# A change to a kernel

A Trainium2 kernel in raw Bass. Each change is traced through the code before it is run; then its result is given, and at the end why.

## The inputs

From the reference program:

~~~python
D_MODEL = 1024
BATCH = 1
SEQ = 256
DEPTH = 2
DEC_BATCH = 8
DEC_SEQ = 1
PAST_LEN = 2048
PAGE_SIZE = 128
N_HEADS = 4
HEAD_DIM = 64
GROUP_W = N_HEADS * HEAD_DIM
A_Q_LORA = 256
A_KV_LORA = 128
A_NOPE = 64
A_ROPE = 32
A_V = HEAD_DIM
ROPE_THETA = 10000.0
B_PATTERNS = ((128, 1), (512, 4), (2048, 16))
B_WIN_MAX = 2048
C_DK = HEAD_DIM
C_DV = HEAD_DIM
D_DK = 128
D_DV = HEAD_DIM
CHUNK = 64
Q_BLOCK = 128
D_FF = 2816
EPS = 1e-6
NEG_BIG = -1e30
MLA_SCALE = 1.0 / math.sqrt(A_NOPE + A_ROPE)
B_SCALE = 1.0 / math.sqrt(HEAD_DIM)
IN_WIDTHS = (A_Q_LORA, A_KV_LORA, A_ROPE,
             GROUP_W, GROUP_W, GROUP_W,
             N_HEADS * C_DK, N_HEADS * C_DK, N_HEADS * C_DV, N_HEADS, N_HEADS, N_HEADS * C_DV,
             N_HEADS * D_DK, N_HEADS * D_DK, N_HEADS * D_DV, N_HEADS * D_DV)
N_IN = sum(IN_WIDTHS)
kernel_name = 'hybrid_mla_dilated_mlstm_hgrn2_step'
~~~

The reference program's inputs, by name, type and shape:

~~~text
x_prompt: float32 [1, 256, 1024]
x_sample: float32 [8, 1, 1024]
cache_mla_latent: float32 [2, 160, 128, 128]
cache_mla_krope: float32 [2, 160, 128, 32]
cache_swa_k: float32 [2, 8, 2048, 4, 64]
cache_swa_v: float32 [2, 8, 2048, 4, 64]
state_mlstm_C: float32 [2, 8, 4, 64, 64]
state_mlstm_n: float32 [2, 8, 4, 64]
state_mlstm_m: float32 [2, 8, 4]
state_hgrn_S: float32 [2, 8, 4, 128, 64]
page_table: int32 [8, 16]
g_ffn1: float32 [2, 1024]
w1_gate: float32 [2, 1024, 2816]
w1_up: float32 [2, 1024, 2816]
w1_down: float32 [2, 2816, 1024]
g_mix: float32 [2, 1024]
w_in: float32 [2, 1024, 3752]
a_gq: float32 [2, 256]
a_wuq: float32 [2, 256, 384]
a_gqn: float32 [2, 64]
a_gqr: float32 [2, 32]
a_gkv: float32 [2, 128]
a_gkr: float32 [2, 32]
a_wukv: float32 [2, 128, 512]
a_gkn: float32 [2, 64]
b_gq: float32 [2, 64]
b_gk: float32 [2, 64]
c_bi: float32 [2, 4]
c_bf: float32 [2, 4]
c_gout: float32 [2, 256]
d_lb_logits: float32 [2, 512]
d_gout: float32 [2, 256]
w_out: float32 [2, 1024, 1024]
g_ffn2: float32 [2, 1024]
w2_gate: float32 [2, 1024, 2816]
w2_up: float32 [2, 1024, 2816]
w2_down: float32 [2, 2816, 1024]
~~~

## The kernel

This version passes the check below. Parts that the changes do not touch are left out, as marked.

~~~python
import concourse.bass as bass
from concourse import mybir
from contextlib import ExitStack
D_MODEL, SEQ, DEPTH, DEC, PAST, PAGE = 1024, 256, 2, 8, 2048, 128
H, HD, GW = 4, 64, 256
QL, KVL, NOPE, ROPE, DK = 256, 128, 64, 32, 128
D_FF, EPS = 2816, 1e-6
PATTERNS = ((128, 1), (512, 4), (2048, 16))
P = 128
NT = SEQ + DEC
KC = D_MODEL // P
FT = D_FF // P
BLK = 3
ROWS = (P, P, DEC)
QKW = NOPE + ROPE
PAGES = PAST // PAGE
NPAT = len(PATTERNS)
# ... lines 18 to 25 left out
SLABS = [(0, W_B, CQ), (BQ, 2 * GW, BQ), (BV, GW, BV), (MQ, 2 * GW, MQ), (MV, GW + 2 * H, MV),
# ... lines 27 to 32 left out
RING = 3
# ... lines 34 to 51 left out
K_SIN = K_COS + BLK * ROPE // 2
K_N = K_SIN + BLK * ROPE // 2
X_MQ, X_MK, X_MV, X_DI, X_CO, X_DG, X_QD, X_F, X_K, X_I, X_LF = 0, 64, 128, 192, 256, 320, 384, 512, 640, 768, 769
X_N = 770
A_SCALE, B_SCALE, M_SCALE, D_SCALE = (NOPE + ROPE) ** -0.5, HD ** -0.5, HD ** -0.5, DK ** -0.5
# ... lines 57 to 63 stand in the diff
N_SCRATCH = 11
CREDIT = 2
OUT_CREDIT = 3
RMAX = bass.bass_isa.ReduceOp.max
def tickets():
    out = []
    for n, (_, _, col) in enumerate(SLABS):
# ... lines 71 to 79 left out
def build(nc, t):
    f32 = mybir.dt.float32
    ACT, ALU, AX = mybir.ActivationFunctionType, mybir.AluOpType, mybir.AxisListType
    MUL, ADD, SUB, MAX, MIN = ALU.mult, ALU.add, ALU.subtract, ALU.max, ALU.min
    ctx = ExitStack()
    with ctx:
# ... lines 86 to 88 left out
        def sem(name):
            if name not in made:
                made[name] = ctx.enter_context(nc.semaphore(name))
            return made[name]
# ... lines 93 to 96 left out
        TM = sb("TM", [P, BLK, TMW])
# ... lines 98 to 116 left out
        sg = sb("sg", [P, 2, NT])
        st = sb("st", [P, 3 * 12])
        rs = sb("rs", [P, 3 * 12])
        rp = sb("rp", [P, 4, BLK * H * ROPE // 2])
# ... lines 121 to 135 left out
        sst = sb("sst", [P, 10])
        decs = sb("decs", [P, 5, (PAGES + 1) * H])
        SB = sb("SB", [P, DEC, NPAT, H])
        jq = sb("jq", [P, 2 * 16 + 3 * 32])
        nst = sb("nst", [P, 16])
        red = sb("red", [P, 2 * HD + 1])
# ... lines 142 to 144 left out
        U = sb("U", [P, 8968])
        def cut(buf, at, *shape):
            n = 1
            for d in shape:
                n *= d
            v = buf[:, at:at + n]
            if len(shape) == 1:
                return v
            names = "abcd"[:len(shape)]
            return v.rearrange("p (" + " ".join(names) + ") -> p " + " ".join(names), **dict(zip(names[1:], shape[1:])))
        actf = act_T[:, :, :].rearrange("p f t -> p (f t)")
# ... lines 156 to 185 left out
        SM = cut(U, 7168, 3, H, DK)
        sqo = cut(U, 3072, 2, 2 * H, HD)
        QD = cut(actf, 0, H, NT)
        FD = cut(actf, H * NT, H, NT)
        KD = cut(actf, 2 * H * NT, H, NT)
        E1 = cut(actf, 3 * H * NT, H, NT)
        D1 = cut(actf, 4 * H * NT, H, NT)
        E1g = cut(actf, 3 * H * NT, BLK, 2 * GW)
        E1v = cut(actf, 3 * H * NT, H, SEQ)
# ... lines 195 to 207 stand in the diff
        Qbc = cut(U, 6144, DEC, GW)
        SI = cut(U, 8192, X_N)
        KB = cut(hf, 0, K_SLOTS, NPAT, GW)
        qm = cut(hf, 0, DEC, GW)
        prod = cut(actf, 3072, NPAT, GW)
        dtmp = bsum[:, 0:2, :, :].rearrange("p a b h -> p a (b h)")
        lsum = mxs[:, 0, :]
        STC = cut(actf, 0, 16, HD)
        STD = cut(actf, 1024, 32, HD)
        OUTER = cut(actf, 3072, 32, HD)
        ps = [ctx.enter_context(nc.psum_tensor(f"bank{i}", [P, 512], f32)) for i in range(8)]
        def bank(i, rows, *shape):
            return cut(ps[i], 0, *shape)[0:rows]
        ident = cst[:, K_ID:K_ID + P]
        Lmask = cut(cst, K_LV, len(LEVELS) - 1, P)
# ... lines 223 to 236 stand in the diff
            eng.wait_ge(loaded[n % RING], (l * (LAYER_SLABS // RING) + more + (n // RING + 1)) * 32)
        def settled(eng):
            eng.sem_inc(sem("settled"), 1)
        block = ctx.enter_context(nc.Block())
        @block.sync
        def _(sp):
            sp.dma_start(pages[:, :], t["page_table"]).then_inc(sem("page_table_loaded"), 16)
            for b in range(2):
                sp.dma_start(xin[:, b, :], t["x_prompt"][0, b * P:(b + 1) * P, :]).then_inc(sem("x_loaded"), 16)
            sp.dma_start(xin[0:DEC, 2, :], t["x_sample"].rearrange("b s d -> (b s) d")).then_inc(sem("x_loaded"), 16)
            for dst, name in ((cst, "constants"), (gcols, "g_col"), (lbx, "lb_col"), (cbias, "c_bias")):
                sp.dma_start(dst[:], t[name]).then_inc(sem("constants_loaded"), 16)
            def ffn(l, f, n0):
                gate, up, down = (t[f"w{f + 1}_{x}"][bass.ds(l, 1)].rearrange("a (c p) n -> p (a c) n", p=P)
                                  for x in ("gate", "up", "down"))
                def gate_up(j, n):
                    dst = ring[:, n % RING, :].rearrange("p (g c n) -> p g c n", g=2, c=KC)
                    sp.dma_start(dst[:, 0], gate[:, :, bass.ds(j * (2 * P), 2 * P)]).then_inc(loaded[n % RING], 16)
                    sp.dma_start(dst[:, 1], up[:, :, bass.ds(j * (2 * P), 2 * P)]).then_inc(loaded[n % RING], 16)
                def down_tile(m, n):
                    dst = ring[:, n % RING, 0:FT * P].rearrange("p (c n) -> p c n", c=FT)
# ... lines 258 to 261 left out
                for j in range(RING):
                    if f == 0:
                        sp.wait_ge(sem("stream_out"), outs + j - 2)
                    else:
                        sp.wait_ge(sem("stream_out"), outs - KC + (OUT_SLABS[j][0] + OUT_SLABS[j][1]))
                    gate_up(j, n0 + j)
                with sp.Fori(1, NG // RING) as i:
                    for r in range(RING):
                        sp.wait_ge(sem("gate_up_out"), tiles + i * (2 * RING) + (2 * r + 2 - 2 * RING))
                        gate_up(i * RING + r, n0 + r)
                for j in range(NG // RING * RING, NG):
                    sp.wait_ge(sem("gate_up_out"), tiles + 2 * (j - RING + 1))
                    gate_up(j, n0 + j)
                for m in range(ND):
                    if m < RING:
                        sp.wait_ge(sem("gate_up_out"), tiles + 2 * (NG + m - RING + 1))
                    else:
                        sp.wait_ge(sem("stream_out"), outs + (m - RING + 1))
                    down_tile(m, n0 + NG + m)
            with sp.Fori(0, DEPTH) as l:
                ffn(l, 0, 0)
                w_in = t["w_in"][bass.ds(l, 1)].rearrange("a (c p) n -> p (a c) n", p=P)
                w_out = t["w_out"][bass.ds(l, 1)].rearrange("a (c p) n -> p (a c) n", p=P)
                def halves(src, c, w, n):
                    dst = ring[:, n % RING, 0:KC * w].rearrange("p (c n) -> p c n", c=KC)
                    for k in range(0, KC, KC // 2):
                        sp.dma_start(dst[:, k:k + KC // 2], src[:, k:k + KC // 2, c:c + w]).then_inc(loaded[n % RING], 16)
                def sample_pages(b, cache, dst, done):
                    src = t[cache][bass.ds(l, 1)].rearrange("a g p c -> p (a g) c")
                    settled(sp)
                    with sp.Fori(0, PAGES) as i:
                        page = sp.value_load(pages[0:1, bass.ds(i + b * PAGES, 1)], min_val=0, max_val=src.shape[1] - 1)
                        sp.dma_start(dst[:, bass.ds(i, 1), :], src[:, bass.ds(page, 1), :]).then_inc(done, 16)
                sp.wait_ge(sem("page_table_loaded"), 16)
                for i, (c, w, _) in enumerate(SLABS):
                    if i < RING:
                        sp.wait_ge(sem("stream_out"), l * (3 * KC) + (KC - RING + i + 1 + OUT_CREDIT))
                    else:
                        sp.wait_ge(sem("w_in_out"), l * NTK + ends[i - RING])
                    halves(w_in, c, w, FFN_SLABS + i)
# ... lines 302 to 331 stand in the diff
            sp.dma_start(t["y_sample"].rearrange("b s d -> (b s) d"), xin[0:DEC, 2, :]).then_inc(sem("y_stored"), 16)
            sp.wait_ge(sem("y_stored"), 32)
        @block.gpsimd
        def _(pool):
# ... lines 336 to 339 left out
            def shift(l, f):
                n = (PAST - 1) * GW
                for b in range(DEC // 2):
                    pool.wait_ge(sem("ffn_tiles"), l * (2 * FT) + (f * FT + 5 * b + 1 + CREDIT))
                    for x in ("k", "v"):
                        src = t[f"cache_swa_{x}"][bass.ds(l, 1)].rearrange("a b t w -> (a b) (t w)")
                        dst = t[f"s_swa_{x}"][bass.ds(l, 1)].rearrange("a b t w -> (a b) (t w)")
                        i = f * (DEC // 2) + b
# ... lines 348 to 353 stand in the diff
                pool.dma_start(wuq[:, :, :], t["a_wuq"][bass.ds(l, 1)].rearrange("a (c p) n -> p (a c) n", p=P))\
                    .then_inc(sem("small_loaded"), 16)
                pool.dma_start(wukv[:, :, :], t["a_wukv"][bass.ds(l, 1)].rearrange("a p (h n) -> p (a h) n", h=H))\
# ... lines 357 to 359 left out
                for name, c, w in (("mla_latent", CKV, KVL), ("mla_krope", CKR, ROPE), ("swa_k", BK, GW), ("swa_v", BV, GW)):
                    pool.dma_start(t["p_" + name][bass.ds(l, 1)].rearrange("a (b p) w -> p (a b) w", p=P),
                                   TM[:, 0:2, c:c + w]).then_inc(sem("rows_stored"), 16)
                    dst = t["s_" + name][bass.ds(l, 1)]
                    if name[0:3] == "mla":
                        dst = dst.rearrange("a b w -> (a b) w")
                    else:
                        dst = dst[:, :, PAST - 1:PAST, :].rearrange("a b t w -> (a b) (t w)")
                    pool.dma_start(dst, TM[0:DEC, 2, c:c + w]).then_inc(sem("rows_stored"), 16)
                pool.wait_ge(sem("mlstm_state"), l + 1)
                pool.dma_start(t["p_mlstm_C"][bass.ds(l, 1)].rearrange("a h k v -> k (a h) v"), CGS[0:HD, :, 0:HD])\
                    .then_inc(sem("prompt_states_stored"), 16)
                pool.dma_start(t["p_mlstm_n"][bass.ds(l, 1)].rearrange("a h k -> k (a h)").unsqueeze(2),
                               CGS[0:HD, :, HD:HD + 1], allow_slow_non_contiguous=True).then_inc(sem("prompt_states_stored"), 16)
                pool.dma_start(t["p_mlstm_m"][bass.ds(l, 1)].rearrange("a (h o) -> (a h) o", o=1),
                               CG[0:H, 7, SEQ - 1:SEQ]).then_inc(sem("prompt_states_stored"), 16)
                pool.wait_ge(sem("hgrn_state"), l + 1)
                pool.dma_start(t["p_hgrn_S"][bass.ds(l, 1)].rearrange("a h k v -> k (a h) v"), DGS)\
                    .then_inc(sem("prompt_states_stored"), 16)
                scr = t["scratch"][bass.ds(l, 1)].rearrange("a b h x -> (a b) h x")
                for g in range(4):
                    pool.dma_start(scr[:, :, g * HD:(g + 1) * HD],
                                   TM[0:DEC, 2, MQ + g * GW:MQ + (g + 1) * GW].rearrange("b (h d) -> b h d", h=H))\
                        .then_inc(sem("scratch_stored"), 16)
                for x, c in ((X_CO, GATE), (X_DG, GATE + GW)):
                    pool.dma_start(scr[:, :, x:x + HD], TM[0:DEC, 2, c:c + GW].rearrange("b (h d) -> b h d", h=H))\
                        .then_inc(sem("scratch_stored"), 16)
                for g in range(3):
                    pool.dma_start(scr[:, :, X_QD + g * DK:X_QD + (g + 1) * DK], SM[0:DEC, g])\
                        .then_inc(sem("scratch_stored"), 16)
                for g in range(2):
                    pool.dma_start(scr[:, :, X_I + g:X_I + g + 1], gTs[:, g, :].unsqueeze(2), allow_slow_non_contiguous=True)\
                        .then_inc(sem("scratch_stored"), 16)
                def rotary_keys(b):
                    kropes = t["cache_mla_krope"][bass.ds(l, 1)].rearrange("a g p c -> p (a g) c")
# ... lines 395 to 401 stand in the diff
                pool.wait_ge(sem("prompt_states_stored"), (l + 1) * 16 * N_PSTATE)
# ... lines 403 to 424 stand in the diff
                    pool.dma_start(t["s_mlstm_C"][bass.ds(l, 1)].rearrange(
                        "a b h k v -> (a b h) k v")[:, 16 * j:16 * j + 16, :], STC[rows]).then_inc(sem("sample_states_stored"), 16)
                    pool.dma_start(t["s_mlstm_n"][bass.ds(l, 1)].rearrange(
                        "a b h k -> (a b h) k")[:, 16 * j:16 * j + 16], nst[rows]).then_inc(sem("sample_states_stored"), 16)
                    pool.dma_start(t["s_hgrn_S"][bass.ds(l, 1)].rearrange(
# ... lines 430 to 435 stand in the diff
                    .then_inc(sem("window_max_all"), 1)
                pool.wait_ge(sem("mixer_done"), l + 1)
# ... lines 438 to 440 left out
            pool.wait_ge(sem("prompt_states_stored"), DEPTH * N_PSTATE * 16)
            pool.wait_ge(sem("sample_states_stored"), DEPTH * N_SSTATE * 16)
        @block.scalar
        def _(act):
# ... lines 445 to 447 left out
            act.activation(lbs[:, :, 0:H], lbs[:, :, H:2 * H], ACT.Exp).then_inc(sem("lb_exp"), 1)
# ... lines 449 to 460 left out
            def ffn(l, f):
                with act.Fori(0, FT // 2) as j:
                    for q in range(2):
                        act.wait_ge(sem("gate_up_out"), l * (2 * FT) + j * 2 + (f * FT + q + 1))
                        act.activation(sg[:, q, :], bank(2 * q, P, NT), ACT.Exp, scale=-1.0).then_inc(sem("gate_exp"), 1)
            def copy_out(l, first, last):
                for k in range(first, last):
                    n, kind, i = TICKETS[k]
                    act.wait_ge(sem("w_in_out"), l * NTK + (k + 1))
                    if kind == "rows":
                        w = GW if n == 4 else SLABS[n][1]
                        dst, src = TM[0:ROWS[i], i, SLABS[n][2]:SLABS[n][2] + w], bank(k % 4, ROWS[i], w)
                    elif kind == "gate":
                        dst, src = sg[0:H, i, :], bank(k % 4, H, NT)
                    else:
                        dst, src = (QD if n == 6 else FD)[:, i, :], bank(k % 4, P, NT)
# ... lines 477 to 483 left out
            with act.Fori(0, DEPTH) as l:
# ... lines 485 to 521 left out
                for j in range(4):
                    rows = slice(32 * j, 32 * j + 32)
# ... lines 524 to 555 left out
                act.activation(emt[:, :, :], gT[:, 2:4, :], ACT.Exp, scale=-1.0).then_inc(sem("mweights_exp"), 1)
                act.wait_ge(sem("forget_bounded"), l + 1)
                act.activation(E1[:, :, :], FD[:, :, :], ACT.Exp, scale=-1.0)
                act.activation(D1[:, :, :], QD[:, :, :], ACT.Exp, scale=-1.0).then_inc(sem("dgates_exp"), 1)
                act.wait_ge(sem("forget_ready"), l + 1)
                act.activation(D1[:, :, :], FD[:, :, :], ACT.Ln).then_inc(sem("forget_log"), 1)
                for i, half in enumerate(LEVELS):
                    act.wait_ge(sem("level_diff"), l * len(LEVELS) + (i + 1))
                    if half > 1:
                        dv, ev = (v.rearrange("p h (n r s) -> p (h n) r s", r=2, s=half) for v in (D1v, E1v))
                        act.activation(ev[:, :, 0, :], dv[:, :, 0, :], ACT.Exp, scale=-1.0)
                        act.activation(ev[:, :, 1, :], dv[:, :, 1, :], ACT.Exp).then_inc(sem("level_exp"), 1)
                    else:
                        act.activation(E1v, D1v, ACT.Exp)
                        act.activation(E2[:, :, :], D1v, ACT.Exp, scale=-1.0).then_inc(sem("level_exp"), 1)
# ... lines 571 to 579 left out
                last.then_inc(sem("end_copied"), 1)
                act.wait_ge(sem("squares3"), l + 1)
                inverse_roots(rs, st, [(0, 16, HD)]).then_inc(sem("roots3"), 1)
# ... lines 583 to 588 stand in the diff
                copy_pages(0, 0)
                for b in range(DEC):
                    for c in range(4):
# ... lines 592 to 595 left out
                        if c == 2:
                            act.wait_ge(sem("kr_turned"), l * DEC + (b + 1))
                            act.copy(krT, bank(2, P, 4 * P)).then_inc(sem("kr_copied"), 1)
                        for g in range(4 * c, 4 * c + 4):
                            n = (l * DEC + b) * PAGES + g
                            act.wait_ge(sem("page_out"), n + 1)
                            act.activation(SQ[:, g % 4, :], bank(4 + g % 4, P, GW), ACT.Square).then_inc(sem("page_squared"), 1)
                    act.wait_ge(sem("page_taken"), (l * DEC + b + 1) * PAGES)
# ... lines 604 to 609 stand in the diff
                last.then_inc(sem("oA_copied"), 1)
                for i in range(4):
                    act.wait_ge(sem("q_spread"), l * 4 + (i + 1))
                    last = act.copy(Qbc[:, 2 * i:2 * i + 2, :], bank(i, P, 2, GW))
                last.then_inc(sem("q_spread_copied"), 1)
# ... lines 615 to 622 stand in the diff
                for g in range(2):
                    for h in range(H):
                        src = cut(ps[4 + g], 0, DEC, H)[0:HD, :, h]
                        last = act.copy(o_T[HD * (h % 2):HD * (h % 2) + HD, 4 + 2 * g + h // 2, SEQ:NT], src)
                last.then_inc(sem("states_copied"), 1)
                act.wait_ge(sem("window_shifted_max"), l + 1)
# ... lines 629 to 635 stand in the diff
                for g in range(2):
                    i = 2 * b + g
# ... lines 638 to 640 left out
        def _(dve):
            dve.memset(sqx[:, :], 0.0).then_inc(sem("ffn_tiles"), CREDIT)
            dve.memset(ssum[:, :], 0.0).then_inc(sem("stream_added"), CREDIT)
            dve.memset(sst[:, :], 0.0).then_inc(sem("stream_out"), OUT_CREDIT)
# ... lines 645 to 647 left out
            dve.tensor_tensor(lbs[:, :, H:2 * H], lbx[:, :, :], rep(lbt[:, 0, :], 1, DEPTH), SUB).then_inc(sem("lb_shifted"), 1)
# ... lines 649 to 673 left out
                                             MUL, MUL).then_inc(sem("h_ready"), 1)
# ... lines 675 to 791 left out
                    .then_inc(sem("qk_final"), 1)
# ... lines 793 to 820 left out
                dve.tensor_tensor(CG[r, 7, T], CG[r, 5, T], CG[r, 3, T], ADD).then_inc(sem("mgates_ready"), 1)
# ... lines 822 to 929 left out
            def context(l, b):
# ... lines 931 to 939 left out
                dve.tensor_tensor(ctxT[:, :, SEQ + b], t1, t0, MUL).then_inc(sem("ctx_done"), 1)
            def latent_samples(l):
                for b in range(DEC):
# ... lines 943 to 957 left out
                    dve.tensor_reduce(lmx[:, 0, :], SA[:, 0:K].rearrange("p (g h) -> p h g", h=H), AX.X, MAX)\
# ... lines 959 to 961 left out
                    dve.tensor_tensor(lmx[:, 2, :], lmx[:, 1, :], new, MAX)
                    dve.drain()
                    dve.tensor_tensor(SA[:, K:], new, lmx[:, 2, :], SUB)
                    sv = SA[:, 0:K].rearrange("p (g h) -> p g h", h=H)
                    dve.tensor_tensor(sv, sv, rep(lmx[:, 2, :], 1, PAGES), SUB).then_inc(sem("latent_shifted"), 1)
# ... lines 967 to 972 stand in the diff
                dve.tensor_tensor(qm[s], rep(TM[s, 2, BQ:BQ + GW], 1, DEC), rep(ident[s, 0:DEC], 2, GW), MUL)
                dve.tensor_tensor(prod[s, 0, :], TM[s, 2, BQ:BQ + GW], TM[s, 2, BK:BK + GW], MUL)
                dve.drain()
                dve.tensor_reduce(nst1[:, 1, :], prod[s, 0, :].rearrange("p (h d) -> p h d", h=H), AX.X, ADD)
                dve.drain()
# ... lines 978 to 1021 stand in the diff
                dve.tensor_copy(HS[:, 1, :], ps[5][r, HD + 1:2 * HD + 1])
                dve.drain()
                dve.scalar_tensor_tensor(sst[r, 4:5], sst[r, 4:5], -1.0, sst[r, 4:5], MUL, MAX)
                dve.drain()
                dve.tensor_tensor(sst[r, 4:5], sst[r, 4:5], sst[r, 9:10], MAX)
                dve.drain()
                dve.reciprocal(sst[r, 4:5], sst[r, 4:5])
                dve.drain()
                dve.tensor_scalar(HS[:, 0, :], ps[5][r, 0:HD], sst[r, 4:5], None, MUL)
# ... lines 1031 to 1040 left out
            def windows(l):
                dve.wait_ge(sem("q_spread_copied"), l + 1)
                settled(dve)
                for b in range(DEC):
                    slot = b % K_SLOTS
                    dve.drain()
                    dve.wait_ge(k_loaded[slot], (l * (DEC // K_SLOTS) + (b // K_SLOTS + 1)) * 16 * NPAT)
                    dve.tensor_tensor(prod, KB[:, slot], rep(Qbc[:, b, :], 1, NPAT), MUL).then_inc(sem("window_products"), 1)
# ... lines 1049 to 1109 left out
        def _(pe):
            def turn(out, src, rows):
                return pe.transpose(out, src, ident[0:rows, 0:rows])
# ... lines 1113 to 1123 left out
                pe.wait_ge(sem("h_ready"), l * (3 * KC) + (2 * f + 1) * KC)
# ... lines 1125 to 1193 left out
                pe.wait_ge(sem("qk_final"), l + 1)
# ... lines 1195 to 1248 left out
                pe.wait_ge(sem("mgates_ready"), l + 1)
# ... lines 1250 to 1319 left out
            def values(l, b):
                pe.wait_ge(sem("latent_summed"), l * DEC + (b + 1))
                if b:
                    pe.wait_ge(sem("ctx_done"), l * DEC + b)
                for g in range(PAGES):
                    pe.matmul(ps[3][:, 128:132], lat(b)[:, g, :], PA[:, g * H:(g + 1) * H],
                              start=(g == 0), stop=(g == PAGES - 1))
                pe.matmul(ps[3][:, 132:136], ones[:, 0:P], lsum[:, :], start=True, stop=True).then_inc(sem("ctx_out"), 1)
            def latent_samples(l):
# ... lines 1329 to 1335 stand in the diff
                        pe.wait_ge(sem("lat_copied"), l * (DEC * 4) + (c - 1))
                    for g in range(4):
                        last = turn(bank(c % 2, P, 4, P)[:, g, :], lat(b)[:, 4 * c + g, :], P)
                    last.then_inc(sem("lat_turned"), 1)
                def rotary_scores(b):
                    pe.wait_ge(sem("kr_copied"), l * DEC + (b + 1))
                    if b:
                        pe.wait_ge(sem("ctx_done"), l * DEC + b)
                    for j in range(4):
                        last = pe.matmul(cut(ps[3], 16 * j, 4, H), krT[:, j * P:(j + 1) * P], qrb[:, b], start=True, stop=True)
                    last.then_inc(sem("kr_scores"), 1)
                turn_pages(0, 0)
                for b in range(DEC):
                    for c in range(4):
                        if c < 3:
                            turn_pages(b, c + 1)
# ... lines 1352 to 1360 stand in the diff
                            n = (l * DEC + b) * PAGES + g
                            if b or g >= 4:
# ... lines 1363 to 1370 left out
                pe.wait_ge(sem("ctx_done"), (l + 1) * DEC)
# ... lines 1372 to 1375 left out
            def samples(l):
                s = slice(0, DEC)
# ... lines 1378 to 1381 left out
                pe.matmul(bank(6, P, DEC, H), ones[s, 0:P], nsm[:, 1], start=True, stop=True)
                for g in range(2):
# ... lines 1384 to 1390 stand in the diff
                settled(pe)
                for g in range(2):
                    last = turn(bank(4 + g, HD, 32), HS[:, g, :], 32)
# ... lines 1394 to 1396 left out
                pe.wait_ge(sem("window_v_loaded"), (l + 1) * DEC * NPAT * 16)
# ... lines 1398 to 1404 left out
            def w_out(l):
                pe.wait_ge(sem("states_copied"), l + 1)
                pe.wait_ge(sem("mixer_done"), l + 1)
                for i, (m0, k) in enumerate(OUT_SLABS):
# ... lines 1409 to 1411 left out
                    for m in range(m0, m0 + k):
                        pe.wait_ge(sem("stream_added"), l * (3 * KC) + (KC + m + 1))
# ... lines 1414 to 1421 left out
                pe.wait_ge(sem("h_ready"), l * (3 * KC) + 2 * KC)
# ... lines 1423 to 1481 left out
def kernel(**x):
# ... lines 1483 to 1511 left out
    t["scratch"] = nc.dram_tensor("scratch", (DEPTH, DEC, H, X_N), f32, kind="Internal").ap()
# ... lines 1513 to 1525 left out
~~~

## The check

Each version is built for the chip and then run in the instruction-level simulator with its race detector on. The run must end, and the outputs must be finite and agree with the reference within bounds. A version can fail by a data race, a semaphore race, a deadlock, NaN or inf, wrong values, a read of memory that it has not written, or a refusal by the build. The simulator fills memory that was never written with NaN and refuses most reads of bytes that still belong to an earlier tile. The race detector takes semaphore waits and drains, with what follows from them, as order. Queue order serves between TensorE's matmuls and transposes, except in the row-tile case below; on another engine it does not order a compute instruction's write after an earlier compute instruction's read, whatever the distance. It also counts as data races, when nothing orders them, two engines on one PSUM bank and 32-partition quadrant, reads included; two matmuls from different row tiles of one tiling mode into one bank and quadrant; and two Pool instructions in which different Q7 cores both read or both write the same 16 partitions, the cores being counted from each operand's start partition. A wait on an engine's compute instruction covers its earlier compute instructions. Most reads of SBUF or PSUM bytes last written under another tensor's name are refused, padding included.

## Change 1, to the kernel above

~~~diff
--- before.py
+++ after.py
@@ -57,7 +57,8 @@
 X_MIN = -43.0
 RING_LAT = 2 * RING
 K_SLOTS = 2
-KR_SP = 4
+KR_EARLY = 3
+KR_SP = 6
 N_STORE = 8
 N_PSTATE = 4
 N_SSTATE = 3 * 4 + 1
@@ -195,13 +196,13 @@
         D1v = cut(actf, 4 * H * NT, H, SEQ)
         CG = cut(hf, 0, KC, NT)
         latU = cut(U, 0, DEC - RING_LAT, PAGES, KVL)
-        kr = cut(U, 4096, DEC, PAGES * ROPE)
-        krT = cut(actf, 5120, 4 * P)
+        krU = cut(U, 4096, DEC - KR_EARLY, PAGES * ROPE)
+        krT = cut(U, 7680, 4 * P)
         def lat(b):
             if b >= RING_LAT:
                 return latU[:, b - RING_LAT]
             return cut(ring[:, (FFN_SLABS + len(SLABS) + b // 2) % RING, :], (b % 2) * PAGES * KVL, PAGES, KVL)
-        SQ = cut(actf, 4096, 4, GW)
+        SQ = cut(U, 6656, 4, GW)
         latT = cut(hf, 0, PAGES, P)
         num, rsk, SA, PA, ssq = (decs[:, i, :] for i in range(5))
         VB = cut(U, 0, DEC, NPAT, GW)
@@ -223,14 +224,18 @@
         selh = cut(cst, K_SELH, H, P)
         cos = cut(cst, K_COS, BLK, ROPE // 2)
         sin = cut(cst, K_SIN, BLK, ROPE // 2)
+        def kr(b):
+            if b >= KR_EARLY:
+                return krU[:, b - KR_EARLY]
+            return (cut(actf, FT * NT - PAGES * ROPE, PAGES * ROPE), rp[:, :, :].rearrange("p a n -> p (a n)")[:, 0:PAGES * ROPE],
+                    sg[:, :, :].rearrange("p a n -> p (a n)")[:, 0:PAGES * ROPE])[b]
         def rotary(b):
-            return kr[:, b, :].rearrange("p (g c) -> p g c", g=PAGES)
+            return kr(b).rearrange("p (g c) -> p g c", g=PAGES)
         def rep(ap, at, n):
             shape = list(ap.shape)
             return ap.unsqueeze(at).broadcast_to(shape[:at] + [n] + shape[at:])
         loaded = [sem(f"slot_loaded_{i}") for i in range(RING)]
-        lat_loaded = [sem(f"latent_loaded_{b}") for b in range(DEC)]
-        kr_loaded = [sem(f"rotary_keys_loaded_{b}") for b in range(DEC)]
+        pages_loaded = [sem(f"pages_loaded_{b}") for b in range(DEC)]
         k_loaded = [sem(f"window_k_loaded_{i}") for i in range(K_SLOTS)]
         ends = [max(i for i, k in enumerate(TICKETS) if k[0] == n) + 1 for n in range(len(SLABS))]
         def slab_arrived(eng, l, n, more=0):
@@ -302,30 +307,46 @@
                 for b in range(RING_LAT):
                     if b % 2 == 0:
                         sp.wait_ge(sem("w_in_out"), l * NTK + ends[len(SLABS) - RING + b // 2])
-                    sample_pages(b, "cache_mla_latent", lat(b), lat_loaded[b])
+                    sample_pages(b, "cache_mla_latent", lat(b), pages_loaded[b])
+                sp.wait_ge(sem("h_ready"), l * (3 * KC) + 2 * KC)
+                sp.wait_ge(sem("qk_final"), l + 1)
+                sp.wait_ge(sem("mgates_ready"), l + 1)
+                for b in range(KR_EARLY):
+                    sample_pages(b, "cache_mla_krope", rotary(b), pages_loaded[b])
                 sp.wait_ge(sem("mixed_turned"), (l + 1) * 4)
                 sp.wait_ge(sem("scratch_stored"), (l + 1) * 16 * N_SCRATCH)
                 sp.wait_ge(sem("prompt_states_stored"), (l + 1) * 16 * N_PSTATE)
-                for b in range(KR_SP):
-                    sample_pages(b, "cache_mla_krope", rotary(b), kr_loaded[b])
+                scr = t["scratch"][bass.ds(l, 1)].rearrange("a b h x -> (a b) h x")
+                for b in range(KR_EARLY, KR_SP):
+                    sample_pages(b, "cache_mla_krope", rotary(b), pages_loaded[b])
+                    if b > KR_EARLY:
+                        continue
+                    for j in range(4):
+                        rows = slice(32 * j, 32 * j + 32)
+                        for dst, src in ((SI[rows, :], scr.rearrange("b h x -> (b h) x")),
+                                         (STC[rows], t["state_mlstm_C"][bass.ds(l, 1)].rearrange(
+                                             "a b h k v -> (a b h) k v")[:, 16 * j:16 * j + 16, :]),
+                                         (nst[rows], t["state_mlstm_n"][bass.ds(l, 1)].rearrange(
+                                             "a b h k -> (a b h) k")[:, 16 * j:16 * j + 16]),
+                                         (sst[rows, 0:1], t["state_mlstm_m"][bass.ds(l, 1)].rearrange(
+                                             "a b (h o) -> (a b h) o", o=1)),
+                                         (STD[rows], t["state_hgrn_S"][bass.ds(l, 1)].rearrange(
+                                             "a b h k v -> (a b h) k v")[:, 32 * j:32 * j + 32, :])):
+                            sp.dma_start(dst, src).then_inc(sem("state_loaded"), 16)
                 for b in range(RING_LAT, DEC):
-                    sample_pages(b, "cache_mla_latent", lat(b), lat_loaded[b])
+                    sample_pages(b, "cache_mla_latent", lat(b), pages_loaded[b])
                 for i, (m, k) in enumerate(OUT_SLABS):
                     sp.wait_ge(sem("ctx_out"), l * DEC + (2 * i + 2))
                     halves(w_out, m * P, k * P, FFN_SLABS + len(SLABS) + i)
-                def window(x, b, dst, done):
-                    src = t[f"cache_swa_{x}"][bass.ds(l, 1)].rearrange("a b t w -> (a b) t w")
-                    for i, (w, d) in enumerate(PATTERNS):
-                        sp.dma_start(dst[:, i, :], src[b, PAST - w:PAST - w + (w // d - 1) * d + 1:d, :]).then_inc(done, 16)
-                sp.wait_ge(sem("ctx_done"), (l + 1) * DEC)
-                for b in range(DEC):
-                    window("v", b, VB[:, b], sem("window_v_loaded"))
+                cache = t["cache_swa_k"][bass.ds(l, 1)].rearrange("a b t w -> (a b) t w")
                 for b in range(DEC):
                     if b == 0:
                         sp.wait_ge(sem("q_spread"), (l + 1) * 4)
                     if b >= K_SLOTS:
                         sp.wait_ge(sem("window_products"), l * DEC + (b - K_SLOTS + 1))
-                    window("k", b, KB[:, b % K_SLOTS], k_loaded[b % K_SLOTS])
+                    for i, (w, d) in enumerate(PATTERNS):
+                        sp.dma_start(KB[:, b % K_SLOTS, i, :], cache[b, PAST - w:PAST - w + (w // d - 1) * d + 1:d, :])\
+                            .then_inc(k_loaded[b % K_SLOTS], 16)
                 ffn(l, 1, FFN_SLABS + MIX_SLABS)
             sp.wait_ge(sem("y_turned"), 6)
             sp.dma_start(t["y_prompt"][0].rearrange("(b p) d -> p b d", p=P), xin[:, 0:2, :]).then_inc(sem("y_stored"), 16)
@@ -348,6 +369,33 @@
                         pool.dma_start(dst[i:i + 1, 0:n].rearrange("a (q n) -> (a q) n", q=64),
                                        src[i:i + 1, GW:GW + n].rearrange("a (q n) -> (a q) n", q=64))\
                             .then_inc(sem("window_shifted"), 16)
+            qd, fd, kd = (jq[:, 32 + 32 * g:64 + 32 * g] for g in range(3))
+            q, k = jq[:, 0:16], jq[:, 16:32]
+            def state_d(l):
+                pool.drain()
+                pool.wait_ge(sem("state_m"), l + 1)
+                pool.tensor_tensor(OUTER, rep(kd, 2, HD), rep(SI[:, X_DI:X_DI + HD], 1, 32), MUL)
+                pool.tensor_tensor(STD, STD, rep(fd, 2, HD), MUL)
+                pool.drain()
+                pool.tensor_tensor(STD, STD, OUTER, ADD)
+                pool.drain()
+                pool.tensor_tensor(OUTER, STD, rep(qd, 2, HD), MUL).then_inc(sem("state_d_products"), 1)
+            def state_c(l):
+                pool.drain()
+                pool.wait_ge(sem("state_exp"), l + 1)
+                pool.tensor_scalar(k, k, sst[:, 8:9], M_SCALE, MUL, MUL)
+                pool.tensor_scalar(cut(actf, 0, 1024), cut(actf, 0, 1024), sst[:, 7:8], None, MUL)
+                pool.tensor_scalar(nst[:, :], nst[:, :], sst[:, 7:8], None, MUL)
+                pool.drain()
+                pool.wait_ge(sem("state_d_summed"), l + 1)
+                O16 = OUTER[:, 0:16, :]
+                pool.tensor_tensor(O16, rep(k, 2, HD), rep(SI[:, X_MV:X_MV + HD], 1, 16), MUL)
+                pool.tensor_tensor(nst[:, :], nst[:, :], k, ADD)
+                pool.drain()
+                pool.tensor_tensor(STC, STC, O16, ADD)
+                pool.tensor_tensor(k, nst[:, :], q, MUL)
+                pool.drain()
+                pool.tensor_tensor(O16, STC, rep(q, 2, HD), MUL).then_inc(sem("states_updated"), 1)
             with pool.Fori(0, DEPTH) as l:
                 pool.dma_start(gains[:, :], t["gains"][bass.ds(l, 1)].rearrange("a n -> (a n)").partition_broadcast(P))\
                     .then_inc(sem("small_loaded"), 16)
@@ -395,7 +443,7 @@
                     settled(pool)
                     with pool.Fori(0, PAGES) as i:
                         page = pool.value_load(pages[0:1, bass.ds(i + b * PAGES, 1)], min_val=0, max_val=kropes.shape[1] - 1)
-                        pool.dma_start(rotary(b)[:, bass.ds(i, 1), :], kropes[:, bass.ds(page, 1), :]).then_inc(kr_loaded[b], 16)
+                        pool.dma_start(rotary(b)[:, bass.ds(i, 1), :], kropes[:, bass.ds(page, 1), :]).then_inc(pages_loaded[b], 16)
                 pool.wait_ge(sem("page_table_loaded"), 16)
                 pool.wait_ge(sem("mixed_turned"), (l + 1) * 4)
                 pool.wait_ge(sem("scratch_stored"), (l + 1) * 16 * N_SCRATCH)
@@ -403,22 +451,20 @@
                 for b in range(DEC):
                     if b + KR_SP < DEC:
                         rotary_keys(b + KR_SP)
+                    pool.drain()
                     pool.wait_ge(sem("latent_max"), l * DEC + b + 1)
                     settled(pool)
                     pool.partition_all_reduce(lmx[:, 1, :], lmx[:, 0, :], P, RMAX).then_inc(sem("latent_max_all"), 1)
+                    if b == 2:
+                        state_d(l)
+                    if b == 4:
+                        state_c(l)
                 pool.wait_ge(sem("ctx_done"), (l + 1) * DEC)
-                pool.wait_ge(sem("scratch_stored"), (l + 1) * 16 * N_SCRATCH)
-                for j in range(4):
-                    rows = slice(32 * j, 32 * j + 32)
-                    pool.dma_start(SI[rows, :], scr.rearrange("b h x -> (b h) x")).then_inc(sem("state_loaded"), 16)
-                    pool.dma_start(STC[rows], t["state_mlstm_C"][bass.ds(l, 1)].rearrange(
-                        "a b h k v -> (a b h) k v")[:, 16 * j:16 * j + 16, :]).then_inc(sem("state_loaded"), 16)
-                    pool.dma_start(nst[rows], t["state_mlstm_n"][bass.ds(l, 1)].rearrange(
-                        "a b h k -> (a b h) k")[:, 16 * j:16 * j + 16]).then_inc(sem("state_loaded"), 16)
-                    pool.dma_start(sst[rows, 0:1], t["state_mlstm_m"][bass.ds(l, 1)].rearrange(
-                        "a b (h o) -> (a b h) o", o=1)).then_inc(sem("state_loaded"), 16)
-                    pool.dma_start(STD[rows], t["state_hgrn_S"][bass.ds(l, 1)].rearrange(
-                        "a b h k v -> (a b h) k v")[:, 32 * j:32 * j + 32, :]).then_inc(sem("state_loaded"), 16)
+                cache = t["cache_swa_v"][bass.ds(l, 1)].rearrange("a b t w -> (a b) t w")
+                for b in range(DEC):
+                    for i, (w, d) in enumerate(PATTERNS):
+                        pool.dma_start(VB[:, b, i, :], cache[b, PAST - w:PAST - w + (w // d - 1) * d + 1:d, :])\
+                            .then_inc(sem("window_v_loaded"), 16)
                 pool.wait_ge(sem("states_updated"), l + 1)
                 for j in range(4):
                     rows = slice(32 * j, 32 * j + 32)
@@ -430,6 +476,7 @@
                         "a b h k v -> (a b h) k v")[:, 32 * j:32 * j + 32, :], STD[rows]).then_inc(sem("sample_states_stored"), 16)
                 pool.dma_start(t["s_mlstm_m"][bass.ds(l, 1)].rearrange("a b (h o) -> (a b h) o", o=1),
                                sst[0:32, 3:4]).then_inc(sem("sample_states_stored"), 16)
+                pool.drain()
                 pool.wait_ge(sem("window_max"), l + 1)
                 settled(pool)
                 pool.partition_all_reduce(wmx[:, 2, :], wmx[:, 0, :], P, RMAX)\
@@ -583,6 +630,8 @@
                 for i in range(4):
                     act.wait_ge(sem("mixed_out"), l * 4 + (i + 1))
                     act.copy(o_T[:, 4 + i, 0:SEQ], bank(4 + i, P, SEQ)).then_inc(sem("mixed_turned"), 1)
+                act.wait_ge(sem("scratch_stored"), (l + 1) * 16 * N_SCRATCH)
+                act.wait_ge(sem("prompt_states_stored"), (l + 1) * 16 * N_PSTATE)
                 def copy_pages(b, c):
                     act.wait_ge(sem("lat_turned"), (l * DEC + b) * 4 + (c + 1))
                     act.copy(latT[:, 4 * c:4 * c + 4, :], bank(c % 2, P, 4, P)).then_inc(sem("lat_copied"), 1)
@@ -604,6 +653,9 @@
                     inverse_roots(rsk, ssq, [(0, PAGES * H, NOPE)]).then_inc(sem("page_roots"), 1)
                     act.wait_ge(sem("latent_shifted"), l * DEC + (b + 1))
                     act.activation(PA, SA, ACT.Exp, scale=A_SCALE).then_inc(sem("latent_exp"), 1)
+                    if b == 3:
+                        act.wait_ge(sem("state_m"), l + 1)
+                        act.activation(sst[:, 7:10], sst[:, 4:7], ACT.Exp).then_inc(sem("state_exp"), 1)
                 act.wait_ge(sem("oA_out"), l + 1)
                 for i in range(2):
                     last = act.copy(o_T[:, i, :], bank(4 + i, P, NT))
@@ -615,8 +667,6 @@
                 act.wait_ge(sem("vnew_turned"), l + 1)
                 act.copy(wmx[:, 1, :], bank(6, P, DEC * H))
                 act.copy(vT[:, :, :], bank(7, P, 2, DEC)).then_inc(sem("vnew_copied"), 1)
-                act.wait_ge(sem("state_m"), l + 1)
-                act.activation(sst[:, 7:10], sst[:, 4:7], ACT.Exp).then_inc(sem("state_exp"), 1)
                 act.wait_ge(sem("squares4"), l + 1)
                 inverse_roots(rs[0:32], st[0:32], [(0, 2, HD)]).then_inc(sem("roots4"), 1)
                 act.wait_ge(sem("states_turned"), l + 1)
@@ -629,7 +679,6 @@
                 act.activation(SB[:, :, :, :], SB[:, :, :, :], ACT.Exp, scale=B_SCALE)
                 act.activation(wmx[:, 3, :], wmx[:, 3, :], ACT.Exp, scale=B_SCALE).then_inc(sem("window_exp"), 1)
                 act.wait_ge(sem("rows_stored"), (l + 1) * 16 * N_STORE)
-                act.wait_ge(sem("scratch_stored"), (l + 1) * 16 * N_SCRATCH)
                 norm(l, 2)
                 ffn(l, 1)
             for b in range(BLK):
@@ -967,6 +1016,25 @@
                     dve.wait_ge(sem("latent_exp"), l * DEC + (b + 1))
                     dve.tensor_reduce(lsum[:, :], PA[:, 0:K].rearrange("p (g h) -> p h g", h=H), AX.X, ADD)\
                         .then_inc(sem("latent_summed"), 1)
+                    if b == 2:
+                        dve.wait_ge(sem("state_loaded"), (l + 1) * 16 * 20)
+                        for j in range(4):
+                            r = slice(32 * j, 32 * j + 32)
+                            dve.tensor_copy(jq[r, 0:32].rearrange("p (g k) -> p g k", g=2),
+                                             SI[r, 0:2 * HD].rearrange("p (g k) -> p g k", g=2)[:, :, 16 * j:16 * j + 16])
+                            dve.tensor_copy(jq[r, 32:128].rearrange("p (g k) -> p g k", g=3),
+                                             SI[r, X_QD:X_I].rearrange("p (g k) -> p g k", g=3)[:, :, 32 * j:32 * j + 32])
+                        dve.tensor_tensor(sst[:, 2:3], sst[:, 0:1], SI[:, X_LF:X_LF + 1], ADD)
+                        dve.drain()
+                        dve.tensor_tensor(sst[:, 3:4], sst[:, 2:3], SI[:, X_I:X_I + 1], MAX)
+                        dve.drain()
+                        dve.tensor_tensor(sst[:, 4:5], sst[:, 2:3], sst[:, 3:4], SUB)
+                        dve.tensor_tensor(sst[:, 5:6], SI[:, X_I:X_I + 1], sst[:, 3:4], SUB)
+                        dve.tensor_scalar(sst[:, 6:7], sst[:, 3:4], -1.0, None, MUL).then_inc(sem("state_m"), 1)
+                    if b == 4:
+                        dve.wait_ge(sem("state_d_products"), l + 1)
+                        dve.tensor_reduce(red[:, HD + 1:], OUTER.rearrange("p k v -> p v k"), AX.X, ADD)\
+                            .then_inc(sem("state_d_summed"), 1)
                 context(l, DEC - 1)
             def spread(l):
                 s = slice(0, DEC)
@@ -978,44 +1046,10 @@
                 dve.tensor_tensor(nsm[:, 1], rep(nst1[:, 1, :], 1, DEC), rep(ident[s, 0:DEC], 2, H), MUL)\
                     .then_inc(sem("q_masked"), 1)
             def states(l):
-                dve.wait_ge(sem("state_loaded"), (l + 1) * 16 * 20)
-                for j in range(4):
-                    r = slice(32 * j, 32 * j + 32)
-                    dve.tensor_copy(jq[r, 0:32].rearrange("p (g k) -> p g k", g=2),
-                                    SI[r, 0:2 * HD].rearrange("p (g k) -> p g k", g=2)[:, :, 16 * j:16 * j + 16])
-                    dve.tensor_copy(jq[r, 32:128].rearrange("p (g k) -> p g k", g=3),
-                                    SI[r, X_QD:X_I].rearrange("p (g k) -> p g k", g=3)[:, :, 32 * j:32 * j + 32])
-                dve.tensor_tensor(sst[:, 2:3], sst[:, 0:1], SI[:, X_LF:X_LF + 1], ADD)
-                dve.drain()
-                dve.tensor_tensor(sst[:, 3:4], sst[:, 2:3], SI[:, X_I:X_I + 1], MAX)
-                dve.drain()
-                dve.tensor_tensor(sst[:, 4:5], sst[:, 2:3], sst[:, 3:4], SUB)
-                dve.tensor_tensor(sst[:, 5:6], SI[:, X_I:X_I + 1], sst[:, 3:4], SUB)
-                dve.tensor_scalar(sst[:, 6:7], sst[:, 3:4], -1.0, None, MUL).then_inc(sem("state_m"), 1)
-                qd, fd, kd = (jq[:, 32 + 32 * g:64 + 32 * g] for g in range(3))
-                dve.tensor_tensor(OUTER, rep(kd, 2, HD), rep(SI[:, X_DI:X_DI + HD], 1, 32), MUL)
-                dve.tensor_tensor(STD, STD, rep(fd, 2, HD), MUL)
-                dve.drain()
-                dve.tensor_tensor(STD, STD, OUTER, ADD)
-                dve.drain()
-                dve.tensor_tensor(OUTER, STD, rep(qd, 2, HD), MUL)
-                dve.drain()
-                dve.tensor_reduce(red[:, HD + 1:], OUTER.rearrange("p k v -> p v k"), AX.X, ADD)
-                dve.wait_ge(sem("state_exp"), l + 1)
                 q, k = jq[:, 0:16], jq[:, 16:32]
-                dve.tensor_scalar(k, k, sst[:, 8:9], M_SCALE, MUL, MUL)
-                dve.drain()
-                O16 = OUTER[:, 0:16, :]
-                dve.tensor_tensor(O16, rep(k, 2, HD), rep(SI[:, X_MV:X_MV + HD], 1, 16), MUL)
-                dve.drain()
-                dve.scalar_tensor_tensor(cut(actf, 0, 1024), cut(actf, 0, 1024), sst[:, 7:8], cut(actf, 3072, 1024), MUL, ADD)
-                dve.scalar_tensor_tensor(nst[:, :], nst[:, :], sst[:, 7:8], k, MUL, ADD)
-                dve.drain()
-                dve.tensor_tensor(O16, STC, rep(q, 2, HD), MUL)
-                dve.tensor_tensor(k, nst[:, :], q, MUL)
-                dve.drain()
-                dve.tensor_reduce(red[:, 0:HD], O16.rearrange("p k v -> p v k"), AX.X, ADD)
-                dve.tensor_reduce(red[:, HD:HD + 1], k, AX.X, ADD).then_inc(sem("states_updated"), 1)
+                dve.wait_ge(sem("states_updated"), l + 1)
+                dve.tensor_reduce(red[:, 0:HD], OUTER[:, 0:16, :].rearrange("p k v -> p v k"), AX.X, ADD)
+                dve.tensor_reduce(red[:, HD:HD + 1], k, AX.X, ADD).then_inc(sem("states_summed"), 1)
                 dve.wait_ge(sem("red_out"), l + 1)
                 r = slice(0, 32)
                 dve.tensor_copy(sst[r, 4:5], ps[5][r, HD:HD + 1])
@@ -1329,7 +1363,7 @@
                 pe.wait_ge(sem("mixed_turned"), (l + 1) * 4)
                 def turn_pages(b, c):
                     if c == 0:
-                        pe.wait_ge(lat_loaded[b], (l + 1) * (PAGES * 16))
+                        pe.wait_ge(pages_loaded[b], (l + 1) * (2 * PAGES * 16))
                     if b:
                         pe.wait_ge(sem("lat_copied"), (l * DEC + b) * 4 + (c - 1))
                     elif c >= 2:
@@ -1352,9 +1386,8 @@
                         elif b + 1 < DEC:
                             turn_pages(b + 1, 0)
                         if c == 2:
-                            pe.wait_ge(kr_loaded[b], (l + 1) * (PAGES * 16))
                             for j in range(4):
-                                last = turn(bank(2, P, 4, P)[:, j, :], kr[:, b, j * P:(j + 1) * P], P)
+                                last = turn(bank(2, P, 4, P)[:, j, :], kr(b)[:, j * P:(j + 1) * P], P)
                             last.then_inc(sem("kr_turned"), 1)
                         pe.wait_ge(sem("lat_copied"), (l * DEC + b) * 4 + (c + 1))
                         for g in range(4 * c, 4 * c + 4):
@@ -1384,7 +1417,7 @@
                     last = turn(bank(7, P, 2, DEC)[:, g, :], TM[s, 2, BV + g * P:BV + (g + 1) * P], DEC)
                 last.then_inc(sem("vnew_turned"), 1)
                 pe.wait_ge(sem("oA_copied"), l + 1)
-                pe.wait_ge(sem("states_updated"), l + 1)
+                pe.wait_ge(sem("states_summed"), l + 1)
                 pe.matmul(bank(5, 32, 2 * HD + 1), cst[:, K_SELJ:K_SELJ + 32], red[:, :], start=True, stop=True)\
                     .then_inc(sem("red_out"), 1)
                 pe.wait_ge(sem("heads_ready"), l + 1)
~~~

### Trace

1. The hunks in order.
 - Constants: `KR_EARLY = 3`, `KR_SP = 6`.
 - Views: `krU` (U 4096, five batches), `krT` to U 7680, `SQ` to U 6656.
 - `kr(b)` puts batches 0, 1, 2 in the tail of `actf`, in `rp` and in `sg`; `pages_loaded` replaces two semaphore lists.
 - SP: early rotary keys, state loads (`SI`, `STC`, `nst`, `sst`, `STD`) during the latent pages; window V loads leave.
 - Pool: `state_d` and `state_c` at b = 2 and b = 4, drains around the reductions, window V loads enter, state loads leave.
 - ACT: two added waits; `state_exp` moves to b = 3; one late wait goes.
 - DVE: state preparation at b = 2, a reduction at b = 4; `states` keeps only the last sums.
 - PE: `pages_loaded` waits, `kr(b)`, `states_summed`.

2. Space. `actf` holds 22·264 = 5808 columns. `kr(0)` is 5296–5808; D1 ends at 5·4·264 = 5280, so these do not meet. `rp` has 4·3·4·16 = 768 columns and `sg` 528, each at least 512. In U: `latU` 0–4096, `krU` 4096–6656, `SQ` 6656–7680, `krT` 7680–8192, `SI` 8192–8962 of 8968. They are disjoint.

3. Does an old user of these bytes remain? `SM` is U 7168–8704, under `SQ`, `krT` and `SI`. Its readers are the scratch DMAs. SP waits `scratch_stored` before loading `SI`, and ACT gains `act.wait_ge(sem("scratch_stored"), (l + 1) * 16 * N_SCRATCH)` before `SQ` and `krT`. The early keys wait `h_ready` (act_T of the first FFN consumed), `qk_final` (rp) and `mgates_ready` (sg). Other users in omitted lines cannot be examined. No fault is visible here.

4. Semaphore arithmetic. Each batch gets 16 latent and 16 rotary pages at 16: 512 per layer, and PE waits `(l + 1) * (2 * PAGES * 16)` = 512, then 1024. Only the full sum meets it, whether SP or Pool issues the pages, so intermediate mixing does no harm. SP loads keys 0–5 and Pool 6 and 7 (b = 0, 1). The state loads run once, at b = 3: 4·5 = 20 DMAs, 320, the value DVE waits for.

5. Can the new waits form a cycle? DVE b = 2 waits `state_loaded`, which SP issues without any latent result. It then gives `state_m`. Pool after its b = 2 reduction takes `state_m` and gives `state_d_products`. ACT b = 3 gives `state_exp`. DVE b = 4 takes the products and gives `state_d_summed`. Pool after its b = 4 reduction takes both and runs `state_c`, then the b = 5 reduction. Each arrow points forward; no cycle.

6. Are the Pool operations legal and ordered? All operands are in SBUF, start at partition 0 and span 128 partitions, so core k stays on its own 16 partitions. The Trainium skill's GPSIMD page says consecutive Pool instructions are not a barrier between the cores; the cross-partition `partition_all_reduce` has a drain before it at the loop top, and the dependent elementwise steps are separated by `pool.drain()`. `STC*decay`, then `+O16`, then `*q`, reproduces the old algebra. `k` is scaled, read by `nst + k`, and overwritten only after a drain. This closes.

7. VB loads moved to Pool. They follow `ctx_done` for all eight batches, so `latU` and `krU` (U 0–6656) have been consumed. PE's count of DEC·NPAT·16 is unchanged.

8. How long must OUTER live now? `state_c` ends with `pool.tensor_tensor(O16, STC, rep(q, 2, HD), MUL)`, into `OUTER[:, 0:16, :]`, that is `actf` 3072–4096. It is read much later, in `states`: `dve.tensor_reduce(red[:, 0:HD], OUTER[:, 0:16, :]...)`. Does anything write those columns in between? `prod = cut(actf, 3072, NPAT, GW)` is 3072–3840, and `spread` writes `prod[s, 0, :]` with `s = slice(0, DEC)`: partitions 0–7, columns 3072–3328.

9. Which comes first on DVE, `spread` or `states`? The call lines are left out. PE settles it: `samples` multiplies `nsm[:, 1]`, which `spread` produces and signals with `q_masked`, before the matmul that gives `red_out`. `states` waits on `red_out`. With `states` first, the nsm that PE reads could not yet hold this layer's values; the passing version, which built OUTER inside `states`, is consistent with `spread` first.

10. And which comes first, Pool's O16 or the `prod` write? Pool runs `state_c` before the b = 5 reduction. DVE at b = 5 reads `lmx[:, 1, :]`, the product of that reduction (the wait itself lies in omitted lines), and then goes through b = 6, 7 and `context(l, DEC - 1)` before `spread`. So O16 is complete, with semaphore order, before `prod` overwrites it. No race arises; the overwrite is deterministic.

11. What does the sum then read? Columns 3072–3328 are k = 0..3 of O16 for all 64 v. On partitions 0–7 those four rows are replaced by window query-key products. Those partitions are j = 0, with (b, h) = batches 0 and 1, all heads. `red[0:8, 0:HD]` is wrong by the difference, then PE sums it through `K_SELJ`, and the mLSTM output of samples 0 and 1 is wrong in each layer. The `nst` part in `jq` is untouched, and so is the HGRN sum, already taken at b = 4. The bytes are under the same tensor and written, so nothing refuses the read; values are finite.

12. The other late use: `windows` writes all of `prod` after `states` has been issued, behind `q_spread_copied` and a drain, which is as late as before. It adds no fault.

13. Weighing: the moved waits and spaces hold where printed. The clobber of O16 by `prod[s, 0, :]` happens on every schedule, is ordered, and feeds `y_sample`. The forecast is finite but wrong values.

Verdict before the run: it gives wrong values (chance of passing: 7 in 100).

### Result

The version failed with a semaphore race.

~~~text
SemaphoreRace: SP (I-1269) increments semaphore 109:pages_loaded_6 from 256 to 272 and is not ordered after Pool (I-2281)'s wait for it >= 256, which can be met by Pool (I-2278) (incremented it to 16), Pool (I-2278) (incremented it to 32), Pool (I-2278) (incremented it to 48), Pool (I-2278) (incremented it to 64), Pool (I-2278) (incremented it to 80), Pool (I-2278) (incremented it to 96), Pool (I-2278) (incremented it to 112), Pool (I-2278) (incremented it to 128), Pool (I-2278) (incremented it to 144), Pool (I-2278) (incremented it to 160), Pool (I-2278) (incremented it to 176), Pool (I-2278) (incremented it to 192), Pool (I-2278) (incremented it to 208), Pool (I-2278) (incremented it to 224), Pool (I-2278) (incremented it to 240), Pool (I-2278) (incremented it to 256) and also by Pool (I-2278) (incremented it to 32), Pool (I-2278) (incremented it to 48), Pool (I-2278) (incremented it t
~~~

## Trying a fix

SP's I-1269 raises `pages_loaded_6` from 256 to 272; Pool's I-2278 supplies the listed increments 16 to 256, and Pool's I-2281 waits for 256. The message is cut after that. No printed Pool line waits there, so I-2281 is likely a completion wait from the added `pool.drain()`. `kr_loaded` becoming `pages_loaded` mixed SP's 16 latent pages with Pool's 16 rotary pages. SP's increments follow neither that wait nor Pool's increments, so step 4's "no harm" fails. Batch 7 has the same slip. Pool's keys need their own semaphores, with both waits in PE; dropping the drain would unorder the reduction. Separately, steps 8 to 11 find `prod` over `OUTER` rows 0 to 3. Final products in rows 16 to 31, free after `state_d_summed`, avoid that.

~~~diff
--- before.py
+++ after.py
@@ -237,4 +237,5 @@
         loaded = [sem(f"slot_loaded_{i}") for i in range(RING)]
         pages_loaded = [sem(f"pages_loaded_{b}") for b in range(DEC)]
+        kr_loaded = [sem(f"rotary_keys_loaded_{b}") for b in range(KR_SP, DEC)]
         k_loaded = [sem(f"window_k_loaded_{i}") for i in range(K_SLOTS)]
         ends = [max(i for i, k in enumerate(TICKETS) if k[0] == n) + 1 for n in range(len(SLABS))]
@@ -389,5 +390,5 @@
                 pool.drain()
                 pool.wait_ge(sem("state_d_summed"), l + 1)
-                O16 = OUTER[:, 0:16, :]
+                O16 = OUTER[:, 16:32, :]
                 pool.tensor_tensor(O16, rep(k, 2, HD), rep(SI[:, X_MV:X_MV + HD], 1, 16), MUL)
                 pool.tensor_tensor(nst[:, :], nst[:, :], k, ADD)
@@ -444,5 +445,5 @@
                     with pool.Fori(0, PAGES) as i:
                         page = pool.value_load(pages[0:1, bass.ds(i + b * PAGES, 1)], min_val=0, max_val=kropes.shape[1] - 1)
-                        pool.dma_start(rotary(b)[:, bass.ds(i, 1), :], kropes[:, bass.ds(page, 1), :]).then_inc(pages_loaded[b], 16)
+                        pool.dma_start(rotary(b)[:, bass.ds(i, 1), :], kropes[:, bass.ds(page, 1), :]).then_inc(kr_loaded[b - KR_SP], 16)
                 pool.wait_ge(sem("page_table_loaded"), 16)
                 pool.wait_ge(sem("mixed_turned"), (l + 1) * 4)
@@ -1049,5 +1050,5 @@
                 q, k = jq[:, 0:16], jq[:, 16:32]
                 dve.wait_ge(sem("states_updated"), l + 1)
-                dve.tensor_reduce(red[:, 0:HD], OUTER[:, 0:16, :].rearrange("p k v -> p v k"), AX.X, ADD)
+                dve.tensor_reduce(red[:, 0:HD], OUTER[:, 16:32, :].rearrange("p k v -> p v k"), AX.X, ADD)
                 dve.tensor_reduce(red[:, HD:HD + 1], k, AX.X, ADD).then_inc(sem("states_summed"), 1)
                 dve.wait_ge(sem("red_out"), l + 1)
@@ -1364,5 +1365,9 @@
                 def turn_pages(b, c):
                     if c == 0:
-                        pe.wait_ge(pages_loaded[b], (l + 1) * (2 * PAGES * 16))
+                        if b < KR_SP:
+                            pe.wait_ge(pages_loaded[b], (l + 1) * (2 * PAGES * 16))
+                        else:
+                            pe.wait_ge(pages_loaded[b], (l + 1) * (PAGES * 16))
+                            pe.wait_ge(kr_loaded[b - KR_SP], (l + 1) * (PAGES * 16))
                     if b:
                         pe.wait_ge(sem("lat_copied"), (l * DEC + b) * 4 + (c - 1))
~~~

Each page-load semaphore now has one incrementing engine. PE counts 512 per layer for batches 0 to 5, and 256 plus 256 for batches 6 and 7. The products move to `actf` 4096 to 5120, apart from `prod` at 3072 to 3840 and the keys from 5296. Two added semaphores are a small cost. Left-out users of `sg`, `rp` or the `actf` tail could still collide, or another hidden race could show, so passing is likelier than not but open. Chance of passing: 66 in 100.

The patched version passed the check.

The run bears out both mends together; neither was run alone, and the patched version was not run on a chip. The patch cures the race by giving each page-load count one issuer, and leaves every load on the queue to which the change gave it. That Pool's keys "need their own semaphores" is too strong: one queue issuing both sets of pages would serve too. Reading I-2281 as the drain's wait stays a guess at unprinted code.

## Why change 1 failed

The rule that decides the case: an increment which a wait for at least a count did not include does not race with that wait when it is ordered after the wait, or after the increments that the wait counted; ordered after neither, it races where the wait can also be met by it in place of one of those. It comes from the check's race rule, shown by the message. Before the change, `lat_loaded[b]` belonged to SP alone and `kr_loaded[b]`, for Pool's batches, to Pool alone.

The overwrite that the trace found has its own rule: a wait orders an overwrite but does not preserve a value that is still to be read. Before the change, `states` built and summed its products itself, after `spread` had used `prod` if step 9's inference holds; the calls that give this order are left out.

For a chip: the Trainium skill's DMA page warns that a shared count can pass before the data has landed. PE waited for the full 512, which is sound. What Pool's early wait guards is not printed, so harm is unclear.

The trace in hindsight. Step 4 went wrong: "Only the full sum meets it, whether SP or Pool issues the pages, so intermediate mixing does no harm." Its arithmetic for PE is right, 512 and then 1024. It took PE's wait for the only one on `pages_loaded`, and did not ask what orders the two issuers of batches 6 and 7. The printed `dma_start` loops have no wait between SP's latents and Pool's keys; that was enough for a suspicion, though not for I-2281 itself. Step 13 therefore ranked no race.

Steps 8 to 11, the overwrite of `OUTER[:, 0:16, :]` by `prod[s, 0, :]`, agree with the printed lines, with the order of `spread` and `states` inferred from PE; their outcome was not seen, since the race stopped the check first. The patched version avoids it by keeping the products in `OUTER[:, 16:32, :]`.

To carry over. When a change merges completion semaphores, list every queue that increments each one, batch by batch; where two unordered queues share one, a full-sum wait in one consumer does not clear partial waits elsewhere, those that no printed line writes included.
